# A change to a kernel

A Trainium2 kernel in Tile for eight cores. Each change is traced through the code before it is run; then its result is given, and at the end why.

## The inputs

From the reference program:

~~~python
D_MODEL = 1024
BATCH = 1
SEQ = 2048
DEPTH = 1
CHUNK = 64
EPS = 1e-6
HG_WIDTH = D_MODEL // 2
HG_DK = 128
HG_DV = 128
HG_HEADS = HG_WIDTH // HG_DK
RW_WIDTH = D_MODEL - HG_WIDTH
RW_HEAD = 64
RW_HEADS = RW_WIDTH // RW_HEAD
RW_DECAY_LORA = 64
RW_A_LORA = 64
RW_GATE_LORA = 128
RW_GN_EPS = 64e-5
HG_COLS = 4 * HG_WIDTH
RW_COLS = 3 * RW_WIDTH + RW_DECAY_LORA + RW_A_LORA + RW_GATE_LORA
IN_COLS = HG_COLS + RW_COLS
D_FF = ((8 * D_MODEL // 3 + 255) // 256) * 256
kernel_name = 'hymba_hgrn2_rwkv7_hybrid_block'
_drawn_inputs = setup_float32
def setup_float32(seed: int = 0) -> dict:
    key = jax.random.key(0)
    ks = jax.random.split(key, 24)
    f32 = jnp.float32
    nrm = lambda k, shape, s: jax.random.normal(k, shape, f32) * s
    return {
        'x': jax.random.normal(ks[0], (BATCH, SEQ, D_MODEL), f32),
        'norm1_w': 1.0 + nrm(ks[1], (DEPTH, D_MODEL), 0.05),
        'w_in': nrm(ks[2], (DEPTH, D_MODEL, IN_COLS), D_MODEL ** -0.5),
        'hg_lower_bounds': nrm(ks[3], (DEPTH + 1, HG_WIDTH), 0.1),
        'hg_norm_w': 1.0 + nrm(ks[4], (DEPTH, HG_WIDTH), 0.05),
        'rw_mix': jax.random.uniform(ks[5], (DEPTH, RW_COLS), f32),
        'rw_w0': jax.random.uniform(ks[6], (DEPTH, RW_WIDTH), f32, -5.0, -0.5),
        'rw_w2': nrm(ks[7], (DEPTH, RW_DECAY_LORA, RW_WIDTH), 0.1 * RW_DECAY_LORA ** -0.5),
        'rw_a0': nrm(ks[8], (DEPTH, RW_WIDTH), 0.5),
        'rw_a2': nrm(ks[9], (DEPTH, RW_A_LORA, RW_WIDTH), 0.5 * RW_A_LORA ** -0.5),
        'rw_g2': nrm(ks[10], (DEPTH, RW_GATE_LORA, RW_WIDTH), RW_GATE_LORA ** -0.5),
        'rw_k_k': 0.85 + nrm(ks[11], (DEPTH, RW_WIDTH), 0.05),
        'rw_k_a': 1.0 + nrm(ks[12], (DEPTH, RW_WIDTH), 0.05),
        'rw_r_k': nrm(ks[13], (DEPTH, RW_HEADS, RW_HEAD), 0.1),
        'rw_ln_w': 1.0 + nrm(ks[14], (DEPTH, RW_WIDTH), 0.05),
        'rw_ln_b': nrm(ks[15], (DEPTH, RW_WIDTH), 0.02),
        'w_out': nrm(ks[16], (DEPTH, D_MODEL, D_MODEL), D_MODEL ** -0.5),
        'norm2_w': 1.0 + nrm(ks[17], (DEPTH, D_MODEL), 0.05),
        'ffn_w1': nrm(ks[18], (DEPTH, D_MODEL, D_FF), D_MODEL ** -0.5),
        'ffn_w3': nrm(ks[19], (DEPTH, D_MODEL, D_FF), D_MODEL ** -0.5),
        'ffn_w2': nrm(ks[20], (DEPTH, D_FF, D_MODEL), D_FF ** -0.5),
        'final_norm_w': 1.0 + nrm(ks[21], (D_MODEL,), 0.05),
    }
def setup_float32(seed=0):
    import zlib
    import numpy as np
    out = dict(_drawn_inputs(seed))
    spreads = {}
    factors = {'hg_lower_bounds': 8.0,
     'hg_norm_w': 2.844,
     'rw_w2': 8.0,
     'rw_k_k': 3.921,
     'rw_k_a': 2.761,
     'rw_ln_w': 3.086,
     'rw_ln_b': 7.759,
     'norm2_w': 2.686}
    for name, (base, spread) in spreads.items():
        noise = np.random.default_rng([zlib.crc32(name.encode()), seed]).standard_normal(out[name].shape)
        drawn = base * np.exp(spread * noise) if base else spread * noise
        out[name] = __import__('jax').numpy.asarray(drawn.astype(out[name].dtype))
    for name, factor in factors.items():
        out[name] = (out[name] * factor).astype(out[name].dtype)
    return out
def setup_inputs():
    return {k: jnp.asarray(v).astype(jnp.bfloat16) for k, v in setup_float32(0).items()}
~~~

## The kernel

This version passes the check below.

~~~python
import itertools
import math
import ml_dtypes
import numpy as np
import concourse.bass as bass
from concourse import mybir
from concourse.libnrt import PhysicalAddress, get_dma_mask_from_physical, logical_to_physical_core_id
AF = mybir.ActivationFunctionType
OP = mybir.AluOpType
BF = mybir.dt.bfloat16
F32 = mybir.dt.float32
P = 128
GROUPS = [list(range(8))]
C0 = math.exp(-0.5)
EPS = 1e-6
GN_EPS = 64e-5
def input_shard_spec():
    return {}
def _consts():
    i = np.arange(P)
    eye = np.eye(P)
    blk = (i[:, None] // 64 == i[None, :] // 64).astype(np.float64)
    cols = [eye, blk, eye - blk / 64, blk / 64, np.full((P, P), 1 / 128.0)]
    s, t = (i % 64)[:, None], np.arange(64)[None, :]
    cols += [-(t > s).astype(np.float64), (t >= s).astype(np.float64)]
    cols.append((s == t).astype(np.float64))
    for b in (1, 2, 4, 8, 16, 32):
        cols.append((((t // b) % 2 == 1) & (s // b == t // b - 1)).astype(np.float64))
    return np.concatenate(cols, axis=1).astype(ml_dtypes.bfloat16)
def _select():
    sel = np.zeros((8, 16, 2))
    for c in range(8):
        if c > 0:
            sel[c, c - 1, 0] = 1
        sel[c, 7 + c, 1] = 1
    return sel.astype(ml_dtypes.bfloat16)
def kernel(tc, ins, outs):
    nc = tc.nc
    V, A, G, T = nc.vector, nc.scalar, nc.gpsimd, nc.tensor
    out = outs[0]
    pid = nc.partition_id()
    cdram = nc.inline_tensor(_consts(), name="consts_tab")
    sdram = nc.inline_tensor(_select(), name="select_tab")
    NCON = _consts().shape[1]
    const = tc.alloc_tile_pool(name="const", bufs=1)
    wst = tc.alloc_tile_pool(name="wst", bufs=4)
    main = tc.alloc_tile_pool(name="main", bufs=1)
    segp = tc.alloc_tile_pool(name="segp", bufs=2)
    tmp = tc.alloc_tile_pool(name="tmp", bufs=2)
    psa = tc.alloc_tile_pool(name="psa", bufs=3, space=bass.MemoryType.PSUM)
    psb = tc.alloc_tile_pool(name="psb", bufs=2, space=bass.MemoryType.PSUM)
    def behind(a, b):
        tc.add_manual_dep(a.ins, b.ins.name, mybir.DependencyInfo(mybir.DependencyClass.NoSync, mybir.DependencyReason.DATA), reason="order")
    phase = dict(pre=None, insts=[], ln=False, hg=True)
    def act(out_, in_, func, **kw):
        i = A.activation(out_, in_, func, **kw)
        if func not in (AF.Square, AF.Identity):
            if phase["pre"] is not None:
                behind(i, phase["pre"])
            phase["insts"].append(i)
        return i
    def table(name):
        p = A.preload_act_table_set(name)
        if phase["pre"] is not None:
            behind(p, phase["pre"])
        for i in phase["insts"]:
            behind(p, i)
        phase.update(pre=p, insts=[], ln="log" in name)
    def pa(s, shape, dt=F32, name="pa"):
        return psa.tile(shape, dt, tag=f"a{s}", name=name)
    def pb(shape, dt=F32, name="pb"):
        return psb.tile(shape, dt, tag="b", name=name)
    x = ins["x"][0]
    xs = [main.tile([P, 1024], BF, name=f"x{s}") for s in range(2)]
    xh = tmp.tile([16, 1024], BF, tag="k2", bufs=3, name="xh")
    con = const.tile([P, NCON], BF, name="con")
    sel = const.tile([16, 2], BF, name="sel")
    table("exp_and_others")
    nc.sync.dma_start(out=xs[0][:], in_=x[bass.ds(pid * 128, 128), :])
    nc.scalar.dma_start(out=xs[1][:], in_=x[bass.ds(pid * 128 + 1024, 128), :])
    nc.scalar.dma_start(out=con[:, 0:P], in_=cdram[:, 0:P])
    nc.sync.dma_start(out=xh[:], in_=x.rearrange("(c r) d -> c r d", r=128)[:, 127, :])
    nc.scalar.dma_start(out=sel[:], in_=sdram[bass.ds(pid, 1), :, :].rearrange("o r c -> (o r) c"))
    c_ = lambda k, n=1: con[:, k * P:(k + n) * P]
    ident, jones, cent, j64, hones = (c_(k) for k in range(5))
    h_ = lambda k, n=1: con[:, 5 * P + 64 * k:5 * P + 64 * (k + n)]
    mask_ar = h_(0, 2).rearrange("p (a t) -> p a t", a=2)
    hgm, id64 = h_(1), h_(2)
    levs = {b: h_(3 + k) for k, b in enumerate((1, 2, 4, 8, 16, 32))}
    def param_rows(tile, names, eng, off=0):
        for nm, r in names:
            ap = ins[nm]
            if nm == "rw_r_k":
                src = ap[0].rearrange("(j q) k -> j (q k)", q=2)
            elif nm == "hg_lower_bounds":
                src = ap.rearrange("l (r p) -> (l r) p", p=P)
            else:
                src = ap[0].rearrange("(r p) -> r p", p=P)
            eng.dma_start(out=tile[off:off + r, :], in_=src)
            off += r
    prow1 = const.tile([30, P], BF, name="prow1")
    prow2 = const.tile([40, P], BF, name="prow2")
    param_rows(prow1, [("norm1_w", 8), ("rw_mix", 14), ("rw_w0", 4), ("rw_a0", 4)], G)
    param_rows(prow2, [("norm2_w", 8), ("rw_k_k", 4), ("rw_k_a", 4), ("rw_r_k", 4)], G)
    w_in = ins["w_in"][0].rearrange("(k p) n -> p k n", p=P)
    def load_win(c0, n, parts=1):
        t = wst.tile([P, 8, 512], BF, tag="w", name="wchunk")
        m = n // parts
        for i in range(parts):
            nc.sync.dma_start(out=t[:, :, i * m:(i + 1) * m], in_=w_in[:, :, c0 + i * m:c0 + (i + 1) * m])
        return t
    HGC = 2048
    w_lin = load_win(HGC + 1536, 256)
    nc.scalar.dma_start(out=con[:, P:NCON], in_=cdram[:, P:NCON])
    w_k = load_win(HGC + 512, 512, 2)
    param_rows(prow2, [("rw_ln_w", 4), ("rw_ln_b", 4), ("hg_norm_w", 4), ("hg_lower_bounds", 8)], nc.sync, 20)
    w2p = const.tile([P, 512], BF, name="w2p")
    a2p = const.tile([P, 512], BF, name="a2p")
    g2s = const.tile([P, 512], BF, name="g2s")
    nc.scalar.dma_start(out=w2p[0:64, :], in_=ins["rw_w2"][0])
    nc.scalar.dma_start(out=a2p[64:128, :], in_=ins["rw_a2"][0])
    nc.scalar.dma_start(out=g2s[:], in_=ins["rw_g2"][0])
    nhalf = const.tile([P, 1], F32, name="nhalf")
    G.memset(nhalf[:], -0.5)
    c_eps = const.tile([P, 1], F32, name="c_eps")
    G.memset(c_eps[:], EPS)
    c_gn = const.tile([P, 1], F32, name="c_gn")
    G.memset(c_gn[:], GN_EPS)
    c_ln = const.tile([P, 1], F32, name="c_ln")
    G.memset(c_ln[:], 10.0 * math.log(2.0))
    c_lh = const.tile([P, 1], F32, name="c_lh")
    G.memset(c_lh[:], math.log(0.5))
    c_one = const.tile([P, 1], F32, name="c_one")
    G.memset(c_one[:], 1.0)
    prm = const.tile([P, 70], F32, name="prm")
    pp = pa(0, [P, 30], BF)
    T.transpose(pp[:], prow1[:], ident[0:30, 0:30])
    V.tensor_copy(prm[:, 0:30], pp[:])
    nw1, mix, a0h, w0h = prm[:, 0:8], prm[:, 8:22], prm[:, 26:30], prm[:, 22:26]
    nw2, kkw, kaw, rkw = prm[:, 30:38], prm[:, 38:42], prm[:, 42:46], prm[:, 46:50]
    lnw, lnb, hgn = prm[:, 50:54], prm[:, 54:58], prm[:, 58:62]
    omix = const.tile([P, 14], F32, name="omix")
    V.tensor_scalar(omix[:], mix, -1.0, 1.0, OP.mult, OP.add)
    V.tensor_scalar(prm[:, 22:30], prm[:, 22:30], 0.5, None, OP.mult)
    def rstd_of(src, n, name, pool=None):
        junk = (pool or tmp).tile([P, 1024], BF, tag="k2", bufs=1 if pool else 3, name="junk")
        ss = (pool or tmp).tile([P, 1], F32, tag="ss", bufs=2, name="ss")
        act(junk[0:n, :], src, AF.Square, accum_out=ss[0:n, :])
        ms = (pool or tmp).tile([P, 1], F32, tag="ms", bufs=2, name="ms")
        V.tensor_scalar(ms[0:n, :], ss[0:n, :], 1.0 / 1024, EPS, OP.mult, OP.add)
        rs = (pool or tmp).tile([P, 1], F32, tag="rs", bufs=2, name=name)
        if phase["ln"]:
            act(rs[0:n, :], ms[0:n, :], AF.Ln)
            act(rs[0:n, :], rs[0:n, :], AF.Exp, scale=-0.5)
        else:
            G.tensor_tensor(rs[0:n, :], ms[0:n, :], nhalf[0:n, :], OP.pow)
        return rs
    bc3 = lambda ap, n: ap.unsqueeze(2).to_broadcast([P, ap.shape[1], n])
    hT = main.tile([P, 8, 258], BF, name="hT")
    for s in range(2):
        rs = rstd_of(xs[s][:], P, "rs")
        xn = tmp.tile([P, 1024], BF, tag="k2", bufs=3, name="xn")
        V.tensor_scalar(xn[:], xs[s][:], rs[:], None, OP.mult)
        pt = pb([P, 8, 128], BF)
        for k in range(8):
            T.transpose(pt[:, k, :], xn[:, k * P:(k + 1) * P], ident)
        V.tensor_tensor(hT[:, :, 129 * s + 1:129 * s + 129], pt[:], bc3(nw1, 128), OP.mult)
    rs = rstd_of(xh[:], 16, "rsh")
    xhn = tmp.tile([16, 1024], BF, tag="k2", bufs=3, name="xhn")
    V.tensor_scalar(xhn[:], xh[:], rs[0:16, :], None, OP.mult)
    ph = pb([P, 8, 2])
    for k in range(8):
        T.matmul(ph[:, k, :], lhsT=xhn[:, k * P:(k + 1) * P], rhs=sel[:], start=True, stop=True)
    V.tensor_tensor(hT[:, :, 0:258:129], ph[:], bc3(nw1, 2), OP.mult)
    G.memset(w2p[64:128, :], 0.0)
    G.memset(a2p[0:64, :], 0.0)
    rs64 = const.tile([P, 1024], BF, name="rs64")
    G.memset(rs64[:], 1.0)
    G.memset(rs64[:].rearrange("p (a t) -> p a t", t=64)[:, :, 0:1], 0.0)
    last_mm, turn = [None], [0]
    def proj(w, c0, one_tag=False):
        turn[0] += 1
        ps = pa(0, [P, 258]) if one_tag and phase["hg"] else pb([P, 258]) if one_tag or turn[0] % 2 else pa(1, [P, 258])
        for k in range(8):
            last_mm[0] = T.matmul(ps[:], lhsT=w[:, k, c0:c0 + P], rhs=hT[:, k, :], start=k == 0, stop=k == 7)
        v = ps[:].rearrange("p (s t) -> p s t", s=2)
        return v[:, :, 1:129], v[:, :, 0:128]
    def shifted(w, c0, ct, dst, one_tag=False):
        cur, prev = proj(w, c0, one_tag)
        t1 = tmp.tile([P, 2, 128], F32, tag="f1", bufs=3, name="t1")
        act(t1[:], cur, AF.Identity, scale=omix[:, ct:ct + 1])
        V.scalar_tensor_tensor(dst, prev, mix[:, ct:ct + 1], t1[:], OP.mult, OP.add)
    big = lambda name, dt=BF: main.tile([P, 2, 4, 128], dt, name=name)
    b1 = lambda name, shape=(P, 2, 512), dt=BF: tmp.tile(list(shape), dt, tag="b2" if dt == BF else "f2", bufs=5 if dt == BF else 3, name=name)
    flat = lambda t: t.rearrange("p s j t -> p (s j t)")
    cn = lambda t: t.rearrange("p s j (n t) -> p (s j n) t", n=2)
    sgf, kf, qf, gn = big("sgf", F32), big("kf"), big("qf"), big("gn")
    vhg = main.tile([P, 2, 512], BF, name="vhg")
    sgm, aT, gT = big("sgm", F32), big("aT"), big("gT")
    kT, rT, vT = big("kT"), big("rT"), big("vT")
    lin = main.tile([P, 2, 128], BF, name="lin")
    l12 = tmp.tile([P, 2, 128], F32, tag="f1", bufs=3, name="l12")
    shifted(w_lin, 0, 12, l12[:])
    act(lin[0:64], l12[0:64], AF.Tanh)
    V.tensor_copy(lin[64:128], l12[64:128])
    dg = main.tile([P, 2, 128], BF, name="dg")
    l13 = tmp.tile([P, 2, 128], F32, tag="f1", bufs=3, name="l13")
    shifted(w_lin, 128, 13, l13[:])
    td = tmp.tile([P, 2, 128], F32, tag="f1", bufs=3, name="td")
    act(td[:], l13[:], AF.Tanh, scale=0.5)
    G.tensor_scalar(dg[:], td[:], 0.5, 0.5, OP.mult, OP.add)
    for j in range(4):
        ps = pb([P, 2, 2, 128])
        T.matmul(ps[:, 0], lhsT=w2p[:, j * P:(j + 1) * P], rhs=lin[:], start=True, stop=True)
        T.matmul(ps[:, 1], lhsT=a2p[:, j * P:(j + 1) * P], rhs=lin[:], start=True, stop=True)
        for k, (dst, b) in enumerate(((sgm, w0h), (aT, a0h))):
            ts = tmp.tile([P, 2, 128], F32, tag="f1", bufs=3, name="ts")
            act(ts[:], ps[:, k], AF.Tanh, scale=0.5, bias=b[:, j:j + 1])
            G.tensor_scalar(dst[:, :, j, :], ts[:], 0.5, 0.5, OP.mult, OP.add)
    def late_params():
        pp = pa(0, [P, 40], BF)
        with tc.issue_after(last_mm[0].ins):
            T.transpose(pp[:], prow2[:], ident[0:40, 0:40])
        V.tensor_copy(prm[:, 30:70], pp[:])
        V.tensor_scalar(oka[:], kaw, -1.0, 1.0, OP.mult, OP.add)
        V.tensor_sub(lb[:], prm[:, 62:66], prm[:, 66:70])
        act(lb[:], lb[:], AF.Tanh, scale=0.5)
        V.tensor_scalar(holb[:], lb[:], -0.25, 0.25, OP.mult, OP.add)
        V.tensor_scalar(hlb[:], lb[:], 0.25, 0.75, OP.mult, OP.add)
        V.tensor_scalar(hgnh[:], hgn, 0.5, None, OP.mult)
    oka, lb, holb, hlb, hgnh = (const.tile([P, 4], F32, name=n) for n in ("oka", "lb", "holb", "hlb", "hgnh"))
    def hg_proj():
        w = load_win(512, 512)
        yield
        for h in range(4):
            cur, _ = proj(w, h * P, True)
            t = tmp.tile([P, 2, 128], F32, tag="f1", bufs=3, name="sg")
            act(t[:], cur, AF.Tanh, scale=0.5)
            V.tensor_scalar(sgf[:, :, h, :], t[:], holb[:, h:h + 1], hlb[:, h:h + 1], OP.mult, OP.add)
            G.tensor_scalar(kf[:, :, h, :], sgf[:, :, h, :], -1.0, 1.0, OP.mult, OP.add)
            yield
        w = load_win(0, 512)
        for h in range(4):
            cur, _ = proj(w, h * P, True)
            t = tmp.tile([P, 2, 128], BF, tag="s1", bufs=8, name="sil")
            act(t[:], cur, AF.Tanh, scale=0.5)
            V.scalar_tensor_tensor(qf[:, :, h, :], t[:], 1.0, cur, OP.add, OP.mult)
            yield
        w = load_win(1024, 512)
        for s in range(2):
            ps = pb([P, 512])
            for k in range(8):
                T.matmul(ps[:], lhsT=hT[:, k, 129 * s + 1:129 * s + 129], rhs=w[:, k, :], start=k == 0, stop=k == 7)
            A.copy(vhg[:, s, :], ps[:])
            yield
    def gate_proj(w):
        gTw = late["gTw"] = main.tile([P, 2, 4, 128], BF, name="gTw", tag="rT")
        for j in range(4):
            ps = pa(1, [P, 2, 128])
            T.matmul(ps[:], lhsT=g2s[:, j * P:(j + 1) * P], rhs=dg[:], start=True, stop=True)
            A.copy(gT[:, :, j, :], ps[:])
            A.mul(gTw[:, :, j, :], ps[:], lnw[:, j:j + 1])
            yield
        pend = []
        for h in range(4):
            ps = pa(1, [P, 258])
            for k in range(8):
                T.matmul(ps[:], lhsT=w[:, k, h * P:(h + 1) * P], rhs=hT[:, k, :], start=k == 0, stop=k == 7)
                if k == 6 and pend:
                    V.scalar_tensor_tensor(*pend.pop(), OP.mult, OP.mult)
                if k < 7:
                    yield
            cur = ps[:].rearrange("p (s t) -> p s t", s=2)[:, :, 1:129]
            t = tmp.tile([P, 2, 128], F32, tag="f1", bufs=3, name="sil")
            V.tensor_scalar(t[:], cur, -80.0, None, OP.max)
            act(t[:], t[:], AF.Exp, scale=-1.0)
            act(t[:], t[:], AF.Ln, bias=c_one[:])
            act(t[:], t[:], AF.Exp, scale=-1.0)
            pend.append((gn[:, :, h, :], t[:], hgn[:, h:h + 1], cur))
            yield
        yield
        V.scalar_tensor_tensor(*pend.pop(), OP.mult, OP.mult)
    st = lambda name, shape, dt=BF, n=1: segp.tile(list(shape), dt, tag=name, name=name, bufs=n)
    bdsc = main.tile([P, 2, 4, 128], BF, name="bdsc")
    G.memset(bdsc[:], 0.0)
    hsnd = main.tile([P, 8, 2, 66], BF, name="hsnd")
    G.memset(hsnd[:, :, :, 65:66], 0.0)
    late = {}
    rs64f = rs64[:]
    heads = [(j, q) for j in range(4) for q in range(2)]
    H = lambda n: slice(64 * n, 64 * n + 64)
    hg = {}
    rw = [dict(), dict()]
    def hg_local():
        table("natural_log_exp_and_others")
        lf = b1("lf", (P, 2, 4, 128), F32)
        act(flat(lf[:]), flat(sgf[:]), AF.Ln)
        hb = b1("hb", (P, 2, 4, 128), F32)
        V.tensor_tensor_scan(flat(hb[:]), rs64f, flat(lf[:]), 0.0, OP.mult, OP.add)
        yield
        hbc = cn(hb[:])
        hc = b1("hc", (P, 2, 4, 128), F32)
        G.tensor_tensor(cn(hc[:]), hbc, hbc[:, :, 32:33].to_broadcast([P, 16, 64]), OP.subtract)
        ex, ex2 = b1("ex"), b1("ex2")
        fl3 = lambda t: t[:].rearrange("p s t -> p (s t)")
        act(fl3(ex), flat(hc[:]), AF.Exp, bias=c_lh[:])
        act(fl3(ex2), flat(hc[:]), AF.Exp, scale=-1.0)
        eref, elr, dec = (main.tile([P, 16], F32, name=n) for n in ("eref", "elr", "dec"))
        act(eref[:], hbc[:, :, 32], AF.Exp)
        act(elr[:], cn(hc[:])[:, :, 63], AF.Exp)
        act(dec[:], hbc[:, :, 63], AF.Exp)
        yield
        qe = main.tile([P, 2, 4, 128], BF, name="qe", tag="kT")
        ke = b1("ke", (P, 2, 4, 128))
        V.tensor_tensor(flat(ke[:]), fl3(ex2), flat(kf[:]), OP.mult)
        V.tensor_tensor(flat(qe[:]), fl3(ex), flat(qf[:]), OP.mult)
        keu = b1("keu", (P, 2, 4, 128))
        G.tensor_tensor(cn(keu[:]), cn(ke[:]), elr[:].unsqueeze(2).to_broadcast([P, 16, 64]), OP.mult)
        d4 = dec[:].rearrange("p (s h n) -> p s h n", s=2, h=4)
        for s in range(2):
            V.tensor_tensor(hsnd[:, :, s, 64:65].rearrange("p (h v) o -> p h v o", h=4), d4[:, s, :, 0:1].unsqueeze(2).to_broadcast([P, 4, 2, 1]),
                            d4[:, s, :, 1:2].unsqueeze(2).to_broadcast([P, 4, 2, 1]), OP.mult)
        yield
        u0s = []
        for s in range(2):
            ps = pb([P, 4, 64])
            for n in range(2):
                for h in range(4):
                    T.matmul(ps[H(n), h, :], lhsT=ke[:, s, h, H(n)], rhs=qe[:, s, h, H(n)], start=True, stop=True)
            for n in range(2):
                V.tensor_tensor(bdsc[H(n), s, :, H(n)], ps[H(n)], hgm[H(n)].unsqueeze(1).to_broadcast([64, 4, 64]), OP.mult)
            pst = pb([P, 4, 128], BF)
            for h in range(4):
                T.transpose(pst[:, h, :], keu[:, s, h, :], ident)
            ket = tmp.tile([P, 4, 128], BF, tag="s1", bufs=8, name="ket")
            A.copy(ket[:], pst[:])
            yield
            u0 = main.tile([P, 4, 128], BF, name=f"u0_{s}")
            for n in range(2):
                ps = pb([P, 4, 128])
                for h in range(4):
                    T.matmul(ps[:, h], lhsT=ket[H(n), h, :], rhs=vhg[H(n), s, h * P:(h + 1) * P], start=True, stop=True)
                if n == 0:
                    A.copy(u0[:], ps[:])
                else:
                    for h in range(4):
                        V.scalar_tensor_tensor(hsnd[:, 2 * h:2 * h + 2, s, 0:64], u0[:, h, :].rearrange("p (v c) -> p v c", v=2),
                                               dec[:, s * 8 + h * 2 + 1:s * 8 + h * 2 + 2], ps[:, h].rearrange("p (v c) -> p v c", v=2), OP.mult, OP.add)
                yield
            u0s.append(u0)
        eh = main.tile([P, 16], BF, name="eh")
        e2v = lambda t: t[:].rearrange("p (m n) -> p m n", n=2)
        V.tensor_copy(e2v(eh)[:, :, 0], e2v(eref)[:, :, 0])
        V.tensor_tensor(e2v(eh)[:, :, 1], e2v(dec)[:, :, 0], e2v(eref)[:, :, 1], OP.mult)
        for s in range(2):
            G.tensor_tensor(u0s[s][:], u0s[s][:], eref[:].rearrange("p (s h n) -> p s h n", s=2, h=4)[:, s, :, 1:2].to_broadcast([P, 4, 128]), OP.mult)
        yield
        hg.update(eh=eh, qe=qe, u0=u0s)
    def a2a(dst, src):
        with tc.collective(replica_groups=GROUPS, shared_outs=[dst], sems=1) as cc:
            (sem,) = cc.sems
            inc = cc.remote_dma_broadcast_einops(dst, src, remote_sem=sem, rearrange="R P S F -> S P R F")
            cc.wait_inc(sem, inc, acquire=[dst])
    def hg_exchange():
        hrcv = late["hrcv"] = main.tile([P, 8, 2, 66], BF, name="hrcv", tag="aT")
        a2a(hrcv[:].rearrange("p c s f -> p c (s f)"), hsnd[:].rearrange("p c s f -> p c (s f)"))
    def hg_chain():
        HST = late["HST"] = main.tile([P, 8, 2, 64], BF, name="HST", tag="kf")
        hrcv = late["hrcv"]
        V.memset(HST[:, 0, 0, :], 0.0)
        for k in range(15):
            c, s, c1, s1 = k % 8, k // 8, (k + 1) % 8, (k + 1) // 8
            V.scalar_tensor_tensor(HST[:, c1, s1, :], HST[:, c, s, :], hrcv[:, c, s, 64:65], hrcv[:, c, s, 0:64], OP.mult, OP.add)
            yield
    def hg_return():
        HST, hin = late["HST"], main.tile([P, 8, 2, 64], BF, name="hin", tag="qf")
        late["hin"] = hin
        a2a(hin[:].rearrange("p c s f -> p c (s f)"), HST[:].rearrange("p c s f -> p c (s f)"))
    kraw, kp = big("kraw"), big("kp")
    ew = {}
    def rw_decay():
        cw = b1("cw", (P, 2, 4, 128), F32)
        V.tensor_tensor_scan(flat(cw[:]), rs64f, flat(sgm[:]), 0.0, OP.mult, OP.add)
        cwc = b1("cwc", (P, 2, 4, 128), F32)
        cwv = cn(cw[:])
        V.tensor_tensor(cn(cwc[:]), cwv, cwv[:, :, 31:32].to_broadcast([P, 16, 64]), OP.subtract)
        cwx = b1("cwx", (P, 2, 4, 128), F32)
        G.tensor_tensor(flat(cwx[:]), flat(cwc[:]), flat(sgm[:]), OP.subtract)
        yield
        e1, e2, e3 = (main.tile([P, 2, 4, 128], BF, name=n) for n in ("e1", "e2", "e3"))
        emid, wc = (main.tile([P, 16], BF, name=n) for n in ("emid", "wc"))
        act(flat(e1[:]), flat(cwc[:]), AF.Exp, scale=-C0)
        act(flat(e3[:]), flat(cwc[:]), AF.Exp, scale=C0)
        act(flat(e2[:]), flat(cwx[:]), AF.Exp, scale=-C0)
        act(emid[:], cwv[:, :, 31], AF.Exp, scale=-C0)
        act(wc[:], cwv[:, :, 63], AF.Exp, scale=-C0)
        dgw = main.tile([P, 2, 4, 128], BF, name="dgw")
        G.tensor_tensor(cn(dgw[:]), id64.unsqueeze(1).to_broadcast([P, 16, 64]), wc[:].unsqueeze(2).to_broadcast([P, 16, 64]), OP.mult)
        ew.update(e1=e1, e2=e2, e3=e3, emid=emid, dgw=dgw)
        yield
    def rw_keys():
        for j in range(4):
            V.tensor_scalar(kraw[:, :, j, :], kT[:, :, j, :], kkw[:, j:j + 1], None, OP.mult)
        sq = b1("sq", (P, 2, 4, 128))
        sqi = act(flat(sq[:]), flat(kraw[:]), AF.Square)
        nrm, inv, kkn, bb = b1("nrm", (P, 2, 512), F32), b1("inv"), b1("kkn"), b1("bb")
        for s in range(2):
            ps = pa(s, [P, 512])
            T.matmul(ps[:], lhsT=jones, rhs=sq[:, s].rearrange("p j t -> p (j t)"), start=True, stop=True)
            V.tensor_scalar(nrm[:, s, :], ps[:], 1e-24, None, OP.max)
        yield
        table("natural_log_exp_and_others")
        behind(phase["pre"], sqi)
        for s in range(2):
            act(nrm[:, s, :], nrm[:, s, :], AF.Ln, scale=float(2 ** 20))
            act(inv[:, s, :], nrm[:, s, :], AF.Exp, scale=-0.5, bias=c_ln[:])
        table("exp_and_others")
        b16 = main.tile([P, 4, 2, 2, 512], BF, name="b16", tag="rcv")
        arr, btk, btu, aru = (b16[:, k] for k in range(4))
        sj = lambda t, s: t[:, s].rearrange("p j t -> p (j t)")
        e1l = cn(ew["e1"][:])[:, :, 63]
        for j in range(4):
            V.tensor_scalar(kp[:, :, j, :], aT[:, :, j, :], kaw[:, j:j + 1], oka[:, j:j + 1], OP.mult, OP.add)
        V.tensor_tensor(flat(kp[:]), flat(kp[:]), flat(kT[:]), OP.mult)
        yield
        for s in range(2):
            V.tensor_tensor(kkn[:, s, :], sj(kraw, s), inv[:, s, :], OP.mult)
            V.tensor_tensor(bb[:, s, :], kkn[:, s, :], sj(aT, s), OP.mult)
            V.tensor_tensor(arr[:, s, 0, :], kkn[:, s, :], sj(ew["e2"], s), OP.mult)
            V.tensor_tensor(btk[:, s, 0, :], bb[:, s, :], sj(ew["e3"], s), OP.mult)
            V.tensor_tensor(btk[:, s, 1, :], sj(kp, s), sj(ew["e3"], s), OP.mult)
            G.tensor_tensor(btu[:, s].rearrange("p a (m t) -> p a m t", t=64), btk[:, s].rearrange("p a (m t) -> p a m t", t=64),
                            e1l[:, 8 * s:8 * s + 8].unsqueeze(1).unsqueeze(3).to_broadcast([P, 2, 8, 64]), OP.mult)
            yield
        ew.update(arr=arr, btk=btk, aru=aru, btu=btu)
    def rw_recep():
        arr, aru = ew["arr"], ew["aru"]
        for s in range(2):
            V.tensor_tensor(arr[:, s, 1, :], rT[:, s].rearrange("p j t -> p (j t)"), ew["e1"][:, s].rearrange("p j t -> p (j t)"), OP.mult)
            G.tensor_tensor(aru[:, s].rearrange("p a (m t) -> p a m t", t=64), arr[:, s].rearrange("p a (m t) -> p a m t", t=64),
                            ew["emid"][:, 8 * s:8 * s + 8].unsqueeze(1).unsqueeze(3).to_broadcast([P, 2, 8, 64]), OP.mult)
            yield
        brk = ew["brk"] = main.tile([P, 2, 4, 128], BF, name="brk", tag="kraw")
        V.tensor_tensor(flat(brk[:]), flat(rT[:]), flat(kp[:]), OP.mult)
        for j in range(4):
            V.tensor_scalar(brk[:, :, j, :], brk[:, :, j, :], rkw[:, j:j + 1], None, OP.mult)
        yield
    def tokmajor(s, src, dst, scale=None):
        ps = pa(s, [P, 4, 128], BF)
        for j in range(4):
            T.transpose(ps[:, j, :], src[:, j * P:(j + 1) * P], ident)
        pv = ps[:].rearrange("p j (q k) -> p (j q) k", q=2)
        if scale is None:
            A.copy(dst, pv)
        else:
            A.mul(dst, pv, scale)
    def rw_local(s):
        d = rw[s]
        arr, btk = ew["arr"][:, s], ew["btk"][:, s]
        AB, AK = st(f"AB{s}", (P, 8, 2, 64)), st(f"AK{s}", (P, 8, 2, 64))
        mbc = mask_ar.unsqueeze(1).to_broadcast([P, 4, 2, 64])
        def score(k, dst):
            for q in range(2):
                ps = pa(s, [P, 4, 2, 64])
                for j in range(4):
                    for n in range(2):
                        c = slice(j * P + 64 * n, j * P + 64 * n + 64)
                        T.matmul(ps[H(n), j], lhsT=btk[H(q), k, c], rhs=arr[H(q), :, c], start=True, stop=True)
                V.tensor_tensor(dst[:, q::2], ps[:], mbc, OP.mult)
        score(0, AB)
        yield
        mt = AB[:, :, 0, :]
        bcl = lambda m: m.unsqueeze(1).to_broadcast([P, 8, 64])
        mb = {}
        for b in (1, 2, 4, 8, 16, 32):
            mb[b] = tmp.tile([P, 8, 64], BF, tag=f"mb{s}" if b > 1 else f"Y{s}", bufs=5 if b > 1 else 2, name="mb")
        V.tensor_tensor(mb[1][:], mt, bcl(levs[1]), OP.mult)
        Tt = tmp.tile([P, 8, 64], BF, tag=f"Tt{s}", bufs=2, name="Tt")
        V.tensor_tensor(Tt[:], mb[1][:], bcl(id64), OP.add)
        V.tensor_tensor(mb[2][:], mt, bcl(levs[2]), OP.mult)
        V.tensor_tensor(mb[4][:], mt, bcl(levs[4]), OP.mult)
        for b in (8, 16, 32):
            G.tensor_tensor(mb[b][:], mt, bcl(levs[b]), OP.mult)
        ps = pa(s, [P, 8, 64])
        for h in range(8):
            for n in range(2):
                T.matmul(ps[H(n), h], lhsT=Tt[H(n), h, :], rhs=ident[H(n), H(n)], start=True, stop=True)
        Tm = tmp.tile([P, 8, 64], BF, tag=f"Tm{s}", bufs=2, name="Tm")
        A.copy(Tm[:], ps[:])
        yield
        fl = lambda t: t[:].rearrange("p h t -> p (h t)")
        for b in (2, 4, 8, 16, 32):
            ps = pa(s, [P, 8, 64])
            for h in range(8):
                for n in range(2):
                    T.matmul(ps[H(n), h], lhsT=mb[b][H(n), h, :], rhs=Tm[H(n), h, :], start=True, stop=True)
            Y = tmp.tile([P, 8, 64], BF, tag=f"Y{s}", bufs=2, name="Y")
            A.copy(Y[:], ps[:])
            if b == 4:
                score(1, AK)
            yield
            ps = pa(s, [P, 8, 64])
            for n in range(2):
                T.matmul(ps[H(n)], lhsT=ident[H(n), H(n)], rhs=Tt[H(n)], start=True, stop=False)
            for h in range(8):
                for n in range(2):
                    T.matmul(ps[H(n), h], lhsT=Y[H(n), h, :], rhs=Tt[H(n), h, :], start=False, stop=h == 7)
            Ttn = tmp.tile([P, 8, 64], BF, tag=f"Tt{s}", bufs=2, name="Tt")
            A.copy(Ttn[:], ps[:])
            if b < 32:
                ps = pa(s, [P, 8, 64])
                for h in range(8):
                    for n in range(2):
                        T.matmul(ps[H(n), h], lhsT=Tt[H(n), h, :], rhs=Y[H(n), h, :], start=True, stop=True)
                Tmn = tmp.tile([P, 8, 64], BF, tag=f"Tm{s}", bufs=2, name="Tm")
                V.tensor_tensor(Tmn[:], ps[:], Tm[:], OP.add)
                Tm = Tmn
            Tt = Ttn
            yield
            if b == 2:
                vt, rtk = st(f"vt{s}", (P, 8, 64)), st(f"rtk{s}", (P, 8, 64))
                bht, kht = st(f"bht{s}", (P, 8, 64)), st(f"kht{s}", (P, 8, 64))
                x0 = segp.tile([P, 8, 128], BF, name="x0", tag=f"snd{s}", bufs=1)
                tokmajor(s, vT[:, s].rearrange("p j t -> p (j t)"), vt[:])
                tokmajor(s, ew["aru"][:, s, 0], x0[:, :, 0:64], -1.0)
            if b == 4:
                tokmajor(s, ew["btu"][:, s, 0], bht[:])
                ps = pa(s, [P, 8, 64])
                for h in range(8):
                    for n in range(2):
                        T.matmul(ps[H(n), h], lhsT=AK[H(n), h, 0, :], rhs=vt[H(n), h, :], start=True, stop=True)
                A.copy(x0[:, :, 64:128], ps[:])
            if b == 8:
                tokmajor(s, ew["btu"][:, s, 1], kht[:])
            if b == 16:
                tokmajor(s, ew["aru"][:, s, 1], rtk[:])
        pq = st(f"pq{s}", (P, 8, 128))
        for hh in (0, 4):
            ps = pa(s, [P, 4, 128])
            for h in range(4):
                for n in range(2):
                    T.matmul(ps[H(n), h], lhsT=Tt[H(n), hh + h, :], rhs=x0[H(n), hh + h, :], start=True, stop=True)
            (A.copy if hh == 0 else V.tensor_copy)(pq[:, hh:hh + 4, :], ps[:])
        yield
        snd = segp.tile([P, 8, 192], BF, name="snd", tag=f"snd{s}", bufs=1)
        V.memset(snd[0:64, :, 128:192], 0.0)
        ps = pa(s, [P, 8, 64])
        dv = ew["dgw"][:, s].rearrange("p j (n t) -> p j n t", n=2)
        for q in range(2):
            for n in range(2):
                T.matmul(ps[H(n), q::2, :], lhsT=ident[:, H(q)], rhs=dv[:, :, n, :], start=True, stop=False)
            for j in range(4):
                for n in range(2):
                    h = 2 * j + q
                    T.matmul(ps[H(n), h], lhsT=pq[H(n), h, 0:64], rhs=bht[H(n), h, :], start=False, stop=j == 3)
        A.copy(snd[:, :, 0:64], ps[:])
        yield
        ps = pa(s, [P, 8, 64])
        for h in range(8):
            for n in range(2):
                T.matmul(ps[H(1 - n), h], lhsT=bht[H(n), h, :], rhs=pq[H(n), h, 64:128], start=True, stop=False)
                T.matmul(ps[H(1 - n), h], lhsT=kht[H(n), h, :], rhs=vt[H(n), h, :], start=False, stop=True)
        V.tensor_copy(snd[:, :, 64:128], ps[:])
        yield
        ps = pa(s, [P, 8, 64])
        for q in range(2):
            T.matmul(ps[64:128, q::2, :], lhsT=ident[:, H(q)], rhs=dv[:, :, 0, :], start=True, stop=False)
            for j in range(4):
                h = 2 * j + q
                T.matmul(ps[64:128, h], lhsT=bht[0:64, h, :], rhs=pq[0:64, h, 0:64], start=False, stop=j == 3)
        A.copy(snd[64:128, :, 128:192], ps[64:128])
        d["snd"] = snd
        yield
        ps = pa(s, [P, 8, 64])
        for h in range(8):
            for n in range(2):
                T.matmul(ps[H(n), h], lhsT=pq[H(n), h, 0:64], rhs=AB[H(n), h, 1, :], start=True, stop=False)
                T.matmul(ps[H(n), h], lhsT=rtk[H(n), h, :], rhs=ident[H(n), H(n)], start=False, stop=True)
        rh = segp.tile([P, 8, 64], BF, name="rh", tag=f"bht{s}", bufs=1)
        A.copy(rh[:], ps[:])
        yield
        ps = pa(s, [P, 512])
        T.matmul(ps[:], lhsT=jones, rhs=ew["brk"][:, s].rearrange("p j t -> p (j t)"), start=True, stop=True)
        bv = st(f"bv{s}", (P, 4, 128))
        V.tensor_tensor(bv[:], ps[:].rearrange("p (a t) -> p a t", a=4), vT[:, s], OP.mult)
        d.update(rh=rh, bv=bv, pq=pq, AB=AB, AK=AK, vt=vt)
        yield
    ST = [main.tile([P, 9, 64], BF, name=f"ST{s}") for s in range(2)]
    def rw_exchange(s):
        rcv = st(f"rcv{s}", (P, 8, 192))
        a2a(rcv[:], rw[s]["snd"][:])
        rw[s]["rcv"] = rcv
    def rw_chain(s):
        rcv = rw[s]["rcv"]
        lo, hi = slice(0, 64), slice(64, 128)
        if s == 0:
            V.memset(ST[0][lo, 0, :], 0.0)
        pm, pn = pa(s, [P, 8, 64]), pa(s, [P, 8, 64])
        for c in range(8):
            T.matmul(pn[lo, c], lhsT=rcv[hi, c, 0:64], rhs=rcv[hi, c, 64:128], start=True, stop=True)
        for c in range(8):
            T.matmul(pm[lo, c], lhsT=rcv[hi, c, 128:192], rhs=rcv[hi, c, 0:64], start=True, stop=True)
        B2 = tmp.tile([P, 8, 64], BF, tag="s1", bufs=8, name="B2")
        V.tensor_tensor(B2[lo], pn[lo], rcv[lo, :, 64:128], OP.add)
        M2 = tmp.tile([P, 8, 64], BF, tag="s1", bufs=8, name="M2")
        A.copy(M2[lo], pm[lo])
        yield "pairs"
        ps = pb([P, 8, 64])
        for c in range(8 if s == 0 else 7):
            T.matmul(ps[lo, c], lhsT=M2[lo, c, :], rhs=ST[s][lo, c, :], start=True, stop=True)
            V.tensor_tensor(ST[s][lo, c + 1, :], ps[lo, c], B2[lo, c, :], OP.add)
            if c == 7:
                V.tensor_copy(ST[1][lo, 0, :], ST[0][lo, 8, :])
            yield
        px = pa(s, [P, 8, 64])
        for c in range(8):
            T.matmul(px[hi, c], lhsT=rcv[lo, c, 0:64], rhs=ST[s][lo, c, :], start=True, stop=True)
        V.tensor_tensor(ST[s][hi, 0:8, :], px[hi], rcv[hi, :, 64:128], OP.add)
        yield
    def rw_return(s):
        hst = segp.tile([P, 8, 64], BF, name="hst", tag=f"rtk{s}", bufs=1)
        a2a(hst[:], ST[s][:, 0:8, :])
        rw[s]["hst"] = hst
    oTs = [main.tile([P, 8, 128], BF, name=f"oT{s}", tag=f"e{s + 2}") for s in range(2)]
    fl = lambda ap: ap.rearrange("p a t -> p (a t)")
    s1 = lambda name: tmp.tile([P, 4, 128], BF, tag="s1", bufs=8, name=name)
    def hg_finish(s):
        oT = oTs[s]
        eh = hg["eh"][:].rearrange("p (s h n) -> p s h n", s=2, h=4)[:, s]
        h4 = late["hin"][:, :, s, :].rearrange("p (h v) c -> p h v c", v=2)
        sts = [s1("s0"), s1("s1")]
        for n in range(2):
            (G if s == 0 else V).tensor_tensor(sts[n][:].rearrange("p h (v c) -> p h v c", v=2), h4, eh[:, :, n:n + 1].unsqueeze(3).to_broadcast([P, 4, 2, 64]), OP.mult)
        yield
        a0_, a1_ = sts
        po = pa(s, [P, 4, 128])
        for h in range(4):
            T.matmul(po[:, h], lhsT=vhg[:, s, h * P:(h + 1) * P], rhs=bdsc[:, s, h, :], start=True, stop=False)
            T.matmul(po[:, h, 0:64], lhsT=a0_[:, h, :], rhs=hg["qe"][:, s, h, 0:64], start=False, stop=False)
            T.matmul(po[:, h, 64:128], lhsT=hg["u0"][s][:, h, :], rhs=hg["qe"][:, s, h, 64:128], start=False, stop=False)
            T.matmul(po[:, h, 64:128], lhsT=a1_[:, h, :], rhs=hg["qe"][:, s, h, 64:128], start=False, stop=True)
            if h < 3:
                yield
        sq = s1("osq")
        act(sq[:], po[:], AF.Square)
        yield
        pm = pa(s, [P, 512])
        T.matmul(pm[:], lhsT=hones, rhs=fl(sq[:]), start=True, stop=True)
        l1 = b1("l1", (P, 512), F32)
        act(l1[:], pm[:], AF.Ln, bias=c_eps[:])
        yield
        os_ = s1("os")
        V.tensor_tensor(os_[:], po[:], gn[:, s], OP.mult)
        r1 = s1("r1")
        act(fl(r1[:]), l1[:], AF.Exp, scale=-0.5)
        yield
        V.tensor_tensor(oT[:, 0:4, :], os_[:], r1[:], OP.mult)
        yield
    def rw_gates(s):
        bv = rw[s]["bv"]
        for j in range(4):
            V.scalar_tensor_tensor(bv[:, j, :], bv[:, j, :], lnb[:, j:j + 1], gT[:, s, j, :], OP.add, OP.mult)
            if j % 2:
                yield
    def rw_finish(s):
        d, oT = rw[s], oTs[s]
        y = s1("y")
        for n in range(2):
            py = pa(s, [P, 4, 64])
            for h, (j, q) in enumerate(heads):
                T.matmul(py[H(q), j], lhsT=d["pq"][H(n), h, 64:128], rhs=d["AB"][H(n), h, 1, :], start=True, stop=False)
                T.matmul(py[H(q), j], lhsT=d["vt"][H(n), h, :], rhs=d["AK"][H(n), h, 1, :], start=False, stop=False)
                T.matmul(py[H(q), j], lhsT=d["hst"][H(n), h, :], rhs=d["rh"][H(n), h, :], start=False, stop=True)
            (A.copy if n + s == 0 else V.tensor_copy)(y[:, :, H(n)], py[:])
            if n == 0:
                yield
        yield
        pc = pa(s, [P, 512])
        T.matmul(pc[:], lhsT=cent, rhs=fl(y[:]), start=True, stop=True)
        sq2 = s1("osq2")
        act(fl(sq2[:]), pc[:], AF.Square)
        yield
        pv = pa(s, [P, 512])
        T.matmul(pv[:], lhsT=j64, rhs=fl(sq2[:]), start=True, stop=True)
        yc = s1("yc")
        V.tensor_tensor(fl(yc[:]), pc[:], late["gTw"][:, s].rearrange("p a t -> p (a t)"), OP.mult)
        l2 = b1("l2", (P, 512), F32)
        act(l2[:], pv[:], AF.Ln, bias=c_gn[:])
        yield
        r2 = s1("r2")
        act(fl(r2[:]), l2[:], AF.Exp, scale=-0.5)
        yield
        V.tensor_tensor(yc[:], yc[:], r2[:], OP.mult)
        V.tensor_tensor(oT[:, 4:8, :], yc[:], d["bv"][:], OP.add)
        yield
    def out_proj(s):
        d, oT = rw[s], oTs[s]
        x1 = main.tile([P, 1024], F32, name=f"x1_{s}", tag=("sgm", "sgf")[s])
        d["x1"] = x1
        pso = [pb([P, 512]) if s == 0 else pa(0, [P, 512]) for n in range(2)]
        for kk in (4, 0):
            for n in range(2):
                if kk == 4:
                    T.matmul(pso[n][:], lhsT=ident, rhs=xs[s][:, n * 512:(n + 1) * 512], start=True, stop=False)
                for k in range(kk, kk + 4):
                    T.matmul(pso[n][:], lhsT=oT[:, k, :], rhs=wout[n][:, k, :], start=False, stop=k == 3)
                if kk == 4:
                    yield
        yield
        ss2 = [tmp.tile([P, 1], F32, tag=f"ssq{n}", bufs=2, name="ssq") for n in range(2)]
        junk = tmp.tile([P, 1024], BF, tag="k2", bufs=3, name="junk")
        for n in range(2):
            act(junk[:, n * 512:(n + 1) * 512], pso[n][:], AF.Square, accum_out=ss2[n][:])
        ms = tmp.tile([P, 1], F32, tag="ms", bufs=2, name="ms")
        V.tensor_tensor(ms[:], ss2[0][:], ss2[1][:], OP.add)
        yield
        rs = tmp.tile([P, 1], F32, tag="rs", bufs=2, name="rs2")
        act(rs[:], ms[:], AF.Ln, scale=1.0 / 1024, bias=c_eps[:])
        act(rs[:], rs[:], AF.Exp, scale=-0.5)
        yield
        xn = tmp.tile([P, 1024], BF, tag="k2", bufs=3, name="xn2")
        V.tensor_scalar(xn[:, 0:512], pso[0][:], rs[:], None, OP.mult)
        act(xn[:, 512:1024], pso[1][:], AF.Identity, scale=rs[:])
        yield
        for g in range(2):
            pt = pa(g, [P, 4, 128], BF)
            for k in range(4):
                T.transpose(pt[:, k, :], xn[:, (4 * g + k) * P:(4 * g + k + 1) * P], ident)
            V.tensor_tensor(h2[:, 4 * g:4 * g + 4, s * P:(s + 1) * P], pt[:], bc3(nw2[:, 4 * g:4 * g + 4], 128), OP.mult)
        yield
        for n in range(2):
            (A.copy if n == 0 else V.tensor_copy)(x1[:, n * 512:(n + 1) * 512], pso[n][:])
        yield
    w2v = ins["ffn_w2"][0].rearrange("(f p) n -> p f n", p=P)
    w1v = ins["ffn_w1"][0].rearrange("(k p) n -> p k n", p=P)
    w3v = ins["ffn_w3"][0].rearrange("(k p) n -> p k n", p=P)
    def gather_store(cc, s, ga, fo):
        phys = lambda lg, arm: logical_to_physical_core_id(lg, arm.node_id_4, trn_type="TRN2")
        sem = cc.sems[s]
        for arm in tc.SwitchCoreId([mybir.EngineType.Pool, mybir.EngineType.SP], n=128):
            r = arm.logical % 8
            root = phys(arm.logical - r, arm)
            to = PhysicalAddress.from_phys(root)
            masks = [get_dma_mask_from_physical(phys(arm.logical - r + k, arm), root) for k in range(8)]
            cc.remote_dma(ga[:, r, :], fo[:], remote_sem=sem, pid=to.pnc, routing_id=to.rid, dma_engine_mask=masks[r])
            if r == 0:
                cc.wait_inc(sem, sum(m.bit_count() for m in masks), acquire=[ga[:]])
                nc.sync.dma_start(out=out[0, s * 1024:(s + 1) * 1024, :].rearrange("(r p) f -> p r f", p=P), in_=ga[:])
    hid = main.tile([P, 22, 256], BF, name="hid", tag="rcv")
    up = {}
    def ffn_load(f0):
        m = min(4, 22 - f0) * P
        for nm, v in (("a", w1v), ("b", w3v)):
            t = up[f0, nm] = wst.tile([P, 8, 512], BF, tag="w", name="wup")
            nc.sync.dma_start(out=t[:, :, 0:m], in_=v[:, :, f0 * P:f0 * P + m])
    def ffn_first(s):
        ps = up["ps", s] = [pa(1, [P, 4, 128]) if s == 0 else pb([P, 4, 128]) for nm in range(2)]
        for f in range(4):
            for pt, nm in zip(ps, "ab"):
                for k in range(8):
                    T.matmul(pt[:, f], lhsT=up[0, nm][:, k, f * P:(f + 1) * P], rhs=h2[:, k, s * P:(s + 1) * P], start=k == 0, stop=k == 7)
            yield
    def ffn_first_gate(s, pool):
        p1, p3 = up["ps", s]
        sl = pool.tile([P, 4, 128], BF, tag="sl", bufs=2, name="sl")
        act(sl[:], p1[:], AF.Silu)
        V.tensor_tensor(hid[:, 0:4, s * P:(s + 1) * P], p3[:], sl[:], OP.mult)
    def ffn():
        tmp.release()
        segp.release()
        ff = tc.alloc_tile_pool(name="ff", bufs=1)
        fw = main.tile([P, 1024], BF, name="fw", tag="kp")
        ga = [ff.tile([P, 8, 1024], BF, name=f"ga{s}") for s in range(2)]
        w2s = [ff.tile([P, 4 if i < 5 else 2, 1024], BF, name=f"w2c{i}") for i in range(6)]
        ffn_load(4)
        for _ in ffn_first(1):
            pass
        for s in range(2):
            ffn_first_gate(s, ff)
        for f0 in range(4, 22, 4):
            nf = min(4, 22 - f0)
            if f0 + 4 < 22:
                ffn_load(f0 + 4)
            for g in range(0, nf, 2):
                p1, p3 = pa(0, [P, 2, 256]), pa(1, [P, 2, 256])
                for pt, wt in ((p1, up[f0, "a"]), (p3, up[f0, "b"])):
                    for f in range(2):
                        for k in range(8):
                            T.matmul(pt[:, f], lhsT=wt[:, k, (g + f) * P:(g + f + 1) * P], rhs=h2[:, k, :], start=k == 0, stop=k == 7)
                sl = ff.tile([P, 2, 256], BF, tag="sl", bufs=2, name="sl")
                act(sl[:], p1[:], AF.Silu)
                V.tensor_tensor(hid[:, f0 + g:f0 + g + 2, :], p3[:], sl[:], OP.mult)
        for f0 in range(0, 22, 4):
            nf = min(4, 22 - f0)
            nc.sync.dma_start(out=w2s[f0 // 4][:, 0:nf, :], in_=w2v[:, f0:f0 + nf, :])
        nc.sync.dma_start(out=fw[:], in_=ins["final_norm_w"][:].unsqueeze(0).to_broadcast([P, 1024]))
        with tc.collective(replica_groups=GROUPS, shared_outs=[g[:] for g in ga], sems=2) as cc:
            for s in range(2):
                x1, fo = rw[s]["x1"], ff.tile([P, 1024], BF, name="fo", tag=("fo", "k2")[s], bufs=1)
                xw = wst.tile([P, 1024], F32, name="xw", tag="w")
                ms = None
                for c in ((slice(0, 512), slice(512, 1024)), (slice(0, 512), slice(512, 768), slice(768, 1024)))[s]:
                    m = c.stop - c.start
                    pd = pa(s, [P, m], name="pd")
                    for f in range(22):
                        T.matmul(pd[:], lhsT=hid[:, f, s * P:(s + 1) * P], rhs=w2s[f // 4][:, f % 4, c], start=f == 0, stop=f == 21)
                    V.tensor_tensor(x1[:, c], x1[:, c], pd[:], OP.add)
                    junk = ff.tile([P, 512], BF, tag="junk", bufs=2, name="junk")
                    ss = ff.tile([P, 1], F32, tag="ssq", bufs=3, name="ssq")
                    act(junk[:, 0:m], x1[:, c], AF.Square, accum_out=ss[:])
                    V.tensor_tensor(xw[:, c], x1[:, c], fw[:, c], OP.mult)
                    nm = ff.tile([P, 1], F32, tag="ms", bufs=3, name="ms")
                    V.tensor_scalar(nm[:], ss[:], 1.0 / 1024, EPS if ms is None else ms[:], OP.mult, OP.add)
                    ms = nm
                rs = ff.tile([P, 1], F32, tag="rs", bufs=2, name="rs3")
                G.tensor_tensor(rs[:], ms[:], nhalf[:], OP.pow)
                V.tensor_scalar(fo[:, 0:576], xw[:, 0:576], rs[:], None, OP.mult)
                act(fo[:, 576:1024], xw[:, 576:1024], AF.Identity, scale=rs[:])
                gather_store(cc, s, ga[s], fo)
        ff.release()
    h2 = main.tile([P, 8, 256], BF, name="h2", tag="hT")
    def drain(*gens):
        gens = list(gens)
        while gens:
            for g in list(gens):
                if next(g, "end") == "end":
                    gens.remove(g)
    def step(g, n=1):
        for _ in range(n):
            if next(g, "end") == "end":
                return False
        return True
    side, hgp = rw_decay(), hg_proj()
    w_r = load_win(HGC, 512)
    step(hgp)
    for w, dst, ct in ((w_k, kT, 4), (w_r, rT, 0)):
        for j in range(4):
            shifted(w, j * P, ct + j, dst[:, :, j, :])
            if ct == 4 and j == 0:
                late_params()
            step(side)
            if ct == 4 and j or ct != 4:
                step(hgp)
        if ct == 4:
            side = itertools.chain(rw_keys(), side)
            w_v = load_win(HGC + 1024, 512)
    while step(side):
        pass
    side = rw_recep()
    step(side)
    phase["hg"] = False
    g0, g1, hgl = rw_local(0), rw_local(1), itertools.chain(hgp, hg_local())
    for j in range(4):
        step(g0)
        if j > 1:
            step(g1)
        shifted(w_v, j * P, 8 + j, vT[:, :, j, :], True)
        step(side)
    for _ in range(9):
        step(g0)
        step(g1)
        step(hgl)
    step(g0, 3)
    rw_exchange(0)
    step(g1)
    step(hgl)
    step(g1)
    while step(hgl):
        pass
    while step(g0):
        pass
    hg_exchange()
    w_g = load_win(1536, 512)
    wov = ins["w_out"][0].rearrange("(k p) n -> p k n", p=P)
    wout = []
    for n in range(2):
        t = wst.tile([P, 8, 512], BF, tag="w", name="woutc")
        nc.sync.dma_start(out=t[:], in_=wov[:, :, n * 512:(n + 1) * 512])
        wout.append(t)
    ffn_load(0)
    with tc.manual_schedule(engines={mybir.EngineType.PE, mybir.EngineType.DVE, mybir.EngineType.Activation}):
        c0, hc, gp = rw_chain(0), hg_chain(), gate_proj(w_g)
        step(c0)
        for _ in range(3):
            step(g1)
            step(c0)
        rw_exchange(1)
        for _ in range(2):
            step(g1)
            step(c0), step(hc)
        while step(g1):
            pass
        c1 = rw_chain(1)
        step(hc), step(gp), step(c0), step(hc), step(gp), step(c0), step(hc), step(gp)
        step(c1)
        step(c0), step(hc)
        step(c1)
        while step(c0):
            pass
        rw_return(0)
        gate = itertools.chain(rw_gates(0), rw_gates(1))
        step(hc), step(gp)
        while step(c1):
            step(hc, 2), step(gp, 2)
        while step(hc):
            pass
        hg_return()
        rw_return(1)
        f0, f1, h0, h1 = rw_finish(0), rw_finish(1), hg_finish(0), hg_finish(1)
        o0, o1, u0 = out_proj(0), out_proj(1), ffn_first(0)
        step(h0)
        step(f0), step(gp, 2), step(f0), step(gp, 4), step(gate), step(f0), step(gp, 4), step(gate), step(f0), step(gp, 4), step(f0)
        step(gate), step(gp, 4), step(gate)
        for g in (f1, h0, h0, h0, f1, h0):
            step(g), step(gp)
        for g in (f0, f1, o0, h1, h0, f1, o0, h1, h1, h1, h1, h0, f1, h1, h0, f1, h1, o1, o1, h1,
                  o0, o0, o0, o1, o0, o0, o1, o1, u0, o1, u0, o1, u0):
            step(g)
        drain(f0, h0, h1, f1)
        drain(u0, o0, o1)
        table("silu_and_others")
    ffn()
    for p in (psb, psa, main, wst, const):
        p.release()
~~~

## The check

Each version is built for the chip and then run in the instruction-level simulator with its race detector on. The run must end, and the outputs must be finite and agree with the reference within bounds. A version can fail by a data race, a semaphore race, a deadlock, NaN or inf, wrong values, a read of memory that it has not written, or a refusal by the build. The simulator fills memory that was never written with NaN and refuses most reads of bytes that still belong to an earlier tile. Tile gives a tile its slot at its first write; tiles of one tag take their slots in the order in which the code first writes them, while other ready work may be reordered; a deadlock over slots is found when the kernel is built.

## Change 1, to the kernel above

~~~diff
--- before.py
+++ after.py
@@ -913,8 +913,8 @@
         step(gate), step(gp, 4), step(gate)
         for g in (f1, h0, h0, h0, f1, h0):
             step(g), step(gp)
-        for g in (f0, f1, o0, h1, h0, f1, o0, h1, h1, h1, h1, h0, f1, h1, h0, f1, h1, o1, o1, h1,
-                  o0, o0, o0, o1, o0, o0, o1, o1, u0, o1, u0, o1, u0):
+        for g in (f0, f1, h1, h0, f1, h1, h1, h1, h1, o0, h0, f1, o0, h1, h0, f1, h1, o0, o1, o1, h1,
+                  o0, o0, o0, o1, o0, o1, u0, o1, o1, u0, o1, u0, o1, u0):
             step(g)
         drain(f0, h0, h1, f1)
         drain(u0, o0, o1)
~~~

### Trace

1. One hunk, the step list inside the manual schedule. The first `o0` moves from place 3 to 10 and the second from 7 to 13, a third `o0` is placed before the first `o1`, and one `o0` leaves the later run. The tail gains one `o1` and one `u0`. Buffers touched by the moved steps: `pso` (tag `b` for s=0, `a0` for s=1), `pt` (tags `a0`, `a1`), `k2`, `ssq`, `ms`, `rs`, `x1`, `h2`, and the `u0` PSUM pair on `a1`. No operand, shape or index changes.

2. Steps per generator. `rw_finish` has 6: two `py`, `pc`, `pv`, `r2`, then `oT[:, 4:8]`. `hg_finish` has 8: `sts`, h=0, 1, 2, h=3 with the square, `pm`, `os_`, then `oT[:, 0:4]`. `out_proj` has 8: k=4..7 for n=0, the same for n=1, k=0..3 for both, square, `rs`, `xn`, `pt` into `h2`, and the `x1` copies. `ffn_first` has 4. Before the list, f0 has taken 5, h0 5, f1 2, h1 0.

3. New numbering: 1 f0(6), 2 f1(3), 3 h1(1), 4 h0(6), 5 f1(4), 6–9 h1(2–5), 10 o0(1), 11 h0(7), 12 f1(5), 13 o0(2), 14 h1(6), 15 h0(8), 16 f1(6), 17 h1(7), 18 o0(3), 19–20 o1(1–2), 21 h1(8), 22–24 o0(4–6), 25 o1(3), 26 o0(7), 27 o1(4), 28 u0(1), 29–30 o1(5–6), 31 u0(2), 32 o1(7), 33 u0(3), 34 o1(8), 35 u0(4). The drain then runs o0(8).

4. Does any `out_proj` step read `oT` before its writer is traced? o0(1) at 10 reads `oT[:, k, :]` for k=4..7, written by f0(6) at 1. o0(3) at 18 reads k=0..3, written by h0(8) at 15. o1(1) at 19 reads halves written by f1(6) at 16. o1(3) at 25 reads what h1(8) wrote at 21. Every read follows its writer, so Tile sees the dependency.

5. Does `u0` read `h2` early? u0(1) at 28 reads `h2[:, k, 0:128]`; o0(7) at 26 writes both g halves of those columns. The s=1 columns come from o1(7) at 32 and are first read in `ffn`, after the list. `h2` takes the slot of `hT`, whose last reader is `gate_proj`; that has 37 yields and receives over 40 steps before the list.

6. Can three `a0` slots deadlock, PE, DVE and Activation being held to program order? h0's `po` is live until `os_` at 11, and `pm` joins it at 4 and is read there: two. `o1`'s two `pso` are written at 19 and 20 and live until 34. The `pt` for g=0 at 26 and at 32 is the third, each read by its own `V.tensor_tensor`. The peak is three, and no write waits for a later release.

7. Tag `a1`: f1's `pc` at 2 is last read by `yc` at 5, with `pv` beside it: two. h1's `po` is live from 6 to 17, and `pm` at 14 makes two. At 26 one `pt`; at 28 `u0` takes two slots that live until `ffn_first_gate`; at 32 the `pt` for g=1 takes the third and is read at once. Three of three, with no excess.

8. Tag `b`: `o0`'s pair is first written at 10 and 13, after `rw_chain` has finished with its tiles. It is freed by o0(8) in the drain. The next `b` tiles come from `ffn_first(1)`, traced later. Two of two.

9. Open accumulation groups: `o0` keeps groups open across other matmuls. Each `pso` is 512 fp32, a whole 2 KiB bank; the Trainium skill's PSUM page says `first_mm` clears bits only in its own bank and quadrants, so other tiles' starts cannot touch them.

10. SBUF rotation: with `o` and `u` removed, the f/h sequence is the same in both lists, so tag `s1` rotates as before. `k2` receives junk0 at 22, xn0 at 24, junk1 at 27, xn1 at 30: junk0 is free after 22 and xn0 is read out at 26, within three slots. `ssq`, `ms` and `rs` hold at most two. `x1_1` at 34 now precedes `x1_0`, but their tags are `sgf` and `sgm`, old tiles long dead.

11. Do the extra steps overrun? o1(8) and u0(4) are the last yields; the drain only ends those generators and completes o0(8). `table("silu_and_others")` still follows all Ln and Exp calls.

12. The change reorders independent work with every producer ahead of its reader. The riskiest spot is o1(7)'s `pt` on the last `a1` slot, closed by its two live neighbours making exactly three. A pass is forecast.

Verdict before the run: it passes the check (chance of passing: 95 in 100).

### Result

The version passed the check.

## Why change 1 passed

A near version read memory that it had not written, or went out of bounds:

~~~text
concourse.bass_interp.WorkerFailure: Worker process crashed during simulation: 1 (exit code 1), 2 (exit code 1), 3 (exit code 1), 4 (exit code 1), 5 (exit code 1), 6 (exit code 1), 7 (exit code 1), 8 (exit code 1)
Worker 1 raised RuntimeError: Attempt to read data for sbuf tensor h2_337 (id: 83) accessed memory that's potentially conflicting with
- hT_178 (line 159, id: 26)
(The other workers' errors are in this exception's `raised`, and on stderr.)
~~~

From that version to this one:

~~~diff
--- before.py
+++ after.py
@@ -915,5 +915,5 @@
             step(g), step(gp)
         for g in (f0, f1, h1, h0, f1, h1, h1, h1, h1, o0, h0, f1, o0, h1, h0, f1, h1, o0, o1, o1, h1,
-                  o0, o0, o0, u0, o1, o0, o0, u0, o1, o1, u0, o1, u0, o1, u0):
+                  o0, o0, o0, o1, o0, o1, u0, o1, o1, u0, o1, u0, o1, u0):
             step(g)
         drain(f0, h0, h1, f1)
~~~

The rule, in the code and the message: `ffn_first(0)` may not be stepped before `out_proj(0)` has written its half of `h2`. Tile takes dependencies from the order in which the code issues accesses, so a read issued before any write has no producer to wait for.

`h2` is `tag="hT"`, so until its first write that slot belongs to `hT`. `out_proj` writes `h2` in its seventh step (`V.tensor_tensor(h2[:, 4 * g:4 * g + 4, s * P:(s + 1) * P]`). The first `u0` step reads `rhs=h2[:, k, s * P:(s + 1) * P]`.

In the passing list the seventh `o0` is entry 26 and the first `u0` entry 28, so `o0, o1, u0` keeps the write first. In the kernel before the change these were entries 26 and 29.

The near version has `o0, o0, o0, u0, o1, o0`: only six `o0` steps precede the `u0` at entry 25, and the seventh comes at entry 27. The sixth step ends with `xn`. The first `u0` matmul therefore read `h2` with nothing written, and the simulator named it: `h2_337` "potentially conflicting with" `hT_178`. The two versions differ only in that run of the list.

`hT` itself is finished: `gate_proj`, its last reader, needs 37 yields and gets 42 steps before this list.

On a chip. No chip run of this version is shown, and a pass in the simulator leaves that open.

The trace in hindsight. The forecast was right. Step 5 decided it: the seventh `o0` at 26 writes columns 0:128 in both halves, and the first `u0` at 28 reads them. Step 3's numbering, on which it rests, recounts correctly (o0 seven entries, o1 eight, u0 four, h1 eight). Step 12 names the last `a1` slot as the riskiest place; that count of three holds, but the near version broke at the order of step 5 instead. The pass settles the slot doubts of steps 6 to 8, the accumulation doubt of step 9 in the simulator, and the rotation doubt of step 10. No step rested on left-out lines.

To carry over. When a hand-written list of generator steps is reordered, count each consumer's first step against the exact producer step that writes its tile, above all where that tile reuses another tile's tag.
